# A change to a kernel

A Trainium2 kernel in Tile. Each change is traced through the code before it is run; then its result is given, and at the end why.

## The inputs

From the reference program:

~~~python
D_MODEL = 1024
BATCH = 1
SEQ = 512
DEPTH = 2
SSM_GROUP_CH = 16
SSM_GROUPS = D_MODEL // 32
SSM_WIDTH = SSM_GROUPS * SSM_GROUP_CH
SSM_STATE = 64
DT_MIN = 1e-3
DT_MAX = 1e-1
EIG_CLIP = 1e-4
HEAD_DIM = 64
ATTN_HEADS = D_MODEL // 128
ATTN_WIDTH = ATTN_HEADS * HEAD_DIM
Q_BLOCK = 128
N_IN = SSM_WIDTH + 3 * ATTN_WIDTH + ATTN_HEADS + 2 * D_MODEL
D_FF = ((8 * D_MODEL + 3 * 256 - 1) // (3 * 256)) * 256
N_MOD = 6
RMS_EPS = 1e-6
kernel_name = "hybrid_s5_fox_gated_block"
_drawn_inputs = setup_inputs
def setup_inputs(seed: int = 0) -> dict:
    key = jax.random.key(seed)
    ks = jax.random.split(key, 32)
    f32 = jnp.float32
    nrm = lambda k, shape, s: jax.random.normal(k, shape, f32) * s
    L, D, G, P, H = DEPTH, D_MODEL, SSM_GROUPS, SSM_STATE, SSM_GROUP_CH
    lam_im0 = jnp.pi * jnp.arange(P, dtype=f32)
    return {
        "x": nrm(ks[0], (BATCH, SEQ, D), 1.0),
        "c": nrm(ks[1], (BATCH, D), 1.0),
        "w_ada": nrm(ks[2], (L, D, N_MOD * D), 0.5 * D ** -0.5),
        "b_ada": nrm(ks[3], (L, N_MOD * D), 0.02),
        "g_pre_mix": 1.0 + nrm(ks[4], (L, D), 0.02),
        "g_post_mix": 1.0 + nrm(ks[5], (L, D), 0.02),
        "g_pre_ffn": 1.0 + nrm(ks[6], (L, D), 0.02),
        "g_post_ffn": 1.0 + nrm(ks[7], (L, D), 0.02),
        "w_in": nrm(ks[8], (L, D, N_IN), D ** -0.5),
        "lam_re": -0.5 + nrm(ks[9], (L, G, P), 0.01),
        "lam_im": lam_im0 + nrm(ks[10], (L, G, P), 0.01),
        "log_dt": jax.random.uniform(ks[11], (L, G), f32, math.log(DT_MIN), math.log(DT_MAX)),
        "b_re": nrm(ks[12], (L, G, P, H), (2 * H) ** -0.5),
        "b_im": nrm(ks[13], (L, G, P, H), (2 * H) ** -0.5),
        "c_re": nrm(ks[14], (L, G, H, P), (2 * P) ** -0.5),
        "c_im": nrm(ks[15], (L, G, H, P), (2 * P) ** -0.5),
        "d_skip": nrm(ks[16], (L, SSM_WIDTH), 1.0),
        "w_glu": nrm(ks[17], (L, SSM_WIDTH, SSM_WIDTH), SSM_WIDTH ** -0.5),
        "b_glu": nrm(ks[18], (L, SSM_WIDTH), 0.02),
        "b_f": jax.random.uniform(ks[19], (L, ATTN_HEADS), f32, 1.0, 5.0),
        "w_pa": nrm(ks[20], (L, SSM_WIDTH, D), SSM_WIDTH ** -0.5),
        "w_pb": nrm(ks[21], (L, ATTN_WIDTH, D), ATTN_WIDTH ** -0.5),
        "w_o": nrm(ks[22], (L, D, D), D ** -0.5),
        "w_ffn_gate": nrm(ks[23], (L, D, D_FF), D ** -0.5),
        "w_ffn_up": nrm(ks[24], (L, D, D_FF), D ** -0.5),
        "w_ffn_down": nrm(ks[25], (L, D_FF, D), D_FF ** -0.5),
    }
def setup_inputs(seed=0):
    import zlib
    import numpy as np
    out = dict(_drawn_inputs(seed))
    spreads = {}
    factors = {'g_pre_mix': 5.599,
     'g_post_mix': 6.293,
     'g_pre_ffn': 5.119,
     'g_post_ffn': 6.879,
     'lam_re': 64.0,
     'lam_im': 11.197,
     'log_dt': 15.536,
     'b_re': 20.527,
     'b_im': 20.955,
     'c_re': 20.299,
     'c_im': 18.779,
     'b_glu': 8.0}
    for name, (base, spread) in spreads.items():
        noise = np.random.default_rng([zlib.crc32(name.encode()), seed]).standard_normal(out[name].shape)
        drawn = base * np.exp(spread * noise) if base else spread * noise
        out[name] = __import__('jax').numpy.asarray(drawn.astype(out[name].dtype))
    for name, factor in factors.items():
        out[name] = (out[name] * factor).astype(out[name].dtype)
    return out
~~~

## The kernel

This version passes the check below. Parts that the changes do not touch are left out, as marked.

~~~python
import contextlib
import numpy as np
import concourse.bacc as bacc
import concourse.bass as bass
import concourse.tile as tile
from concourse import mybir
from concourse.bass_utils import run_bass_kernel_spmd
from concourse.masks import make_causal_mask, make_identity
F32 = mybir.dt.float32
F32R = mybir.dt.float32r
BF16 = mybir.dt.bfloat16
I32 = mybir.dt.int32
# ... lines 13 to 15 left out
L, S, D, FF = 2, 512, 1024, 2816
KT = D // 128
FT = FF // 128
H = 8
# ... lines 20 to 35 stand in the diff
        for e in list(self.side):
            if e[0] <= self.t:
                self.step(e)
    def wait(self, cond):
        while not cond():
            e = min(self.side, key=lambda e: e[0])
            self.t = max(self.t, e[0])
            self.step(e)
    def run(self, jobs, look=11.0, ring=3):
        i, ahead, held, got = 0, 0.0, 0, []
        for k, (cost, (_, n), prep, body) in enumerate(jobs):
            while i < len(jobs) and (i <= k or (ahead < look and held + jobs[i][1][0] <= ring)):
                c, (m, _), p, _ = jobs[i]
                got.append(p() if p else None)
                ahead += c
                held += m
                i += 1
            body(got.pop(0))
            ahead -= cost
            held -= n
            self.poll()
# ... lines 57 to 63 stand in the diff
        if kw.get("tile_position", (0, 0))[1]:
            W.t += 0.025
        else:
            W.t += n / 2400 * (1 if rhs.dtype != F32 else 2 if kw.get("is_transpose") else 4)
    with contextlib.ExitStack() as ctx:
        ctx.enter_context(tc.manual_schedule(engines={mybir.EngineType.PE}))
        cp = ctx.enter_context(tc.tile_pool(name="cp", bufs=1))
        wp = ctx.enter_context(tc.tile_pool(name="wp", bufs=2))
        bp = ctx.enter_context(tc.tile_pool(name="bp", bufs=1))
        qp = ctx.enter_context(tc.tile_pool(name="qp", bufs=11))
        tp = ctx.enter_context(tc.tile_pool(name="tp", bufs=4))
        sp = ctx.enter_context(tc.tile_pool(name="sp", bufs=4))
        pg = ctx.enter_context(tc.tile_pool(name="pg", bufs=4, space=PSUM))
        ps = ctx.enter_context(tc.tile_pool(name="ps", bufs=2, space=PSUM))
        def slot(i, dt=F32, name="b", shape=(128, 4, 512)):
            return bp.tile(list(shape), dt, tag=f"slot{i}", name=name)
        def quad(shape=(128, 2, 512), dt=F32, name="p"):
            return qp.tile(list(shape), dt, tag="quad", name=name)
        def tmp(shape=(128, 512), dt=F32, name="t"):
            return tp.tile(list(shape), dt, tag="tmp", name=name)
# ... lines 84 to 87 left out
        def gps(name="gp"):
            return pg.tile([128, 512], F32, tag="g", name=name)
# ... lines 90 to 92 left out
            return ps.tile([128, 512], F32, tag="s", name=name)
        xT = cp.tile([128, KT, S], F32, name="xT")
        vec = cp.tile([128, L, NV], F32, name="vec")
        lam = cp.tile([128, 3, L * NP], F32, name="lam")
# ... lines 97 to 104 stand in the diff
        identb = cp.tile([128, 128], BF16, name="identb")
        make_identity(nc, identb)
        maskb = cp.tile([128, 128], BF16, name="maskb")
# ... lines 108 to 115 stand in the diff
        modg = cp.tile([128, L, 4, 8], F32, name="modg")
        hbg = cp.tile([128, L, 4], F32, name="hbg")
        v.tensor_scalar(hbg, vec[:, :, VBG:VBG + 4], 0.5, None, ALU.mult)
        have = set()
        def derive(l, m, c0, c1):
            sl = mod[:, l, 8 * m + c0:8 * m + c1]
            def gv(at):
                return vec[:, l, at + c0:at + c1]
            if m == 1:
                v.scalar_tensor_tensor(modg[:, l, 0, c0:c1], sl, 1.0, gv(VG1), ALU.add, ALU.mult)
            elif m == 4:
                v.scalar_tensor_tensor(modg[:, l, 2, c0:c1], sl, 1.0, gv(VG3), ALU.add, ALU.mult)
# ... lines 128 to 133 left out
        def ada_first(q):
            p = mps("adap")
            for kh in range(2):
                w = slot(4 + (2 * q + kh) % 6, name="aw0", shape=(128, 4, 4, 128))
                nc.sync.dma_start(w, a["w_ada0"][q, kh])
                wv = w.rearrange("p k m (j i) -> p k j m i", j=4)
                for k in range(4):
                    kt = 4 * kh + k
                    for j in range(4):
                        mm(p[32 * j:32 * j + 32, 0:128], cond[:, kt:kt + 1].to_broadcast([128, 32]),
                           wv[:, k, j], start=(kt == 0), stop=(kt == KT - 1), tile_position=(0, 32 * j))
            tr = tmp([128, 2, 2, 32], name="adat")
            v.transpose(tr.rearrange("p a b c -> p (a b c)"), p[:, 0:128])
            for m in range(2):
                c0, c1 = 2 * q, 2 * q + 2
                v.tensor_tensor(mod[:, 0, 8 * m + c0:8 * m + c1], tr[:, m, :, 0],
                                vec[:, 0, 8 * m + c0:8 * m + c1], ALU.add)
                derive(0, m, c0, c1)
        def ada_later(ns, pace):
            for n in ns:
                l, m = divmod(n, 6)
                for hf in range(2):
                    acc = sp.tile([128, 512], F32, tag="acc", name="acc", bufs=1)
                    for q in range(4):
                        w = wp.tile([128, 1024], F32, tag="wraw", name="aw", bufs=3)
                        nc.sync.dma_start(w, a["w_ada"][n - 2, hf, q])
                        for i in range(2):
# ... lines 161 to 164 left out
                            else:
                                v.scalar_tensor_tensor(acc, wk, cond[:, kt:kt + 1], acc, ALU.mult, ALU.add)
                        yield pace if q < 3 else pace + 2.0
                    p = aps("adap")
                    av = acc.rearrange("p (m j i) -> p m j i", m=4, j=4)
                    for j in range(4):
                        mm(p[32 * j:32 * j + 32, 0:128], ones, av[:, :, j, :], start=True, stop=True,
                           tile_position=(0, 32 * j))
                    tr = tmp([128, 128], name="adat")
                    v.transpose(tr, p[:, 0:128])
                    c0, c1 = 4 * hf, 4 * hf + 4
                    v.tensor_tensor(mod[:, l, 8 * m + c0:8 * m + c1],
# ... lines 177 to 191 stand in the diff
        def at_slot(i):
            t = slot(i, F32R, "kept", (128, 2, 1024))
            return t[:, 0], t[:, 1]
        ALL = slice(0, 512)
        HALF = (slice(0, 256), slice(256, 512))
        def gemm(p, w, xs, kts, off=0, first=True, last=True, cs=ALL):
            hi, lo = w
            n = len(kts)
            for i, kt in enumerate(kts):
                c = off + 128 * i
                xh, xl = (x[:, cs] for x in xs(kt))
                mm(p[:, cs], hi[:, c:c + 128], xh, start=(first and i == 0), stop=False)
# ... lines 204 to 212 left out
        def rms_sums(sqs, n):
            nt = n // 128
            p = mps("ssp")
            for t in range(nt):
                for i, sq in enumerate(sqs):
                    mm(p[:, t:t + 1], sq[:, 128 * t:128 * t + 128], ones[:, 0:1],
                       start=(i == 0), stop=(i == len(sqs) - 1))
                    W.t += 0.2
            m, y, t1, t2 = (sp.tile([128, nt], F32, tag=x, name=x, bufs=2) for x in ("nm", "ny", "nt", "nu"))
            yi = sp.tile([128, nt], I32, tag="nyi", name="nyi", bufs=2)
            v.tensor_scalar(m, p[:, 0:nt], 1.0 / D, 1e-6, ALU.mult, ALU.add)
            v.tensor_scalar(yi, m.bitcast(I32), 1, None, ALU.arith_shift_right)
            v.tensor_scalar(yi, yi, -1, 0x5f3759df, ALU.mult, ALU.add)
            g0 = yi.bitcast(F32)
            v.tensor_tensor(t1, g0, g0, ALU.mult)
            v.tensor_tensor(t1, t1, m, ALU.mult)
            v.scalar_tensor_tensor(t2, t1, -10.0 / 3, t1, ALU.add, ALU.mult)
            v.scalar_tensor_tensor(y, t2, 5.0, g0, ALU.add, ALU.mult)
            v.scalar_tensor_tensor(t1, y, 0.375 * 0.375, y, ALU.mult, ALU.mult)
            v.tensor_tensor(t1, t1, m, ALU.mult)
            v.scalar_tensor_tensor(y, t1, -3.0, y, ALU.add, ALU.mult)
            f = -0.5 * 0.375
            return y, f
        def rms_bcast(yf, n):
            y, f = yf
            q = mps("rbp")
            for t in range(n // 128):
                mm(q[:, 128 * t:128 * t + 128], y[:, t:t + 1].to_broadcast([128, 128]), ident,
                   start=True, stop=True)
            rb = half("rb") if n == 256 else tmp(name="rb")
            sc.mul(rb, q[:, 0:n], f)
# ... lines 244 to 255 stand in the diff
        def h_pair(l, which, hs, rb, j, cs):
            gi, si = (0, 0) if which == 0 else (2, 24)
            n = cs.stop - cs.start
            if n > 256:
                w = [tmp([128, n], name="hw") for _ in range(2)]
                for i in range(2):
                    v.tensor_tensor(w[i], xT[:, 2 * j + i, cs], rb, ALU.mult)
            else:
                t = ch("hw")
                w = [t[:, 0], t[:, 1]]
                v.tensor_tensor(t, xT[:, 2 * j:2 * j + 2, cs], rb.unsqueeze(1).to_broadcast([128, 2, n]), ALU.mult)
            hi, lo = (x[j // 2][:, 2 * (j % 2):2 * (j % 2) + 2, cs] for x in hs)
            for i in range(2):
                k = 2 * j + i
                v.tensor_scalar(w[i], w[i], modg[:, l, gi, k:k + 1], mod[:, l, si + k:si + k + 1],
                                ALU.mult, ALU.add)
# ... lines 272 to 278 stand in the diff
        class Next:
            def __init__(self, r):
                self.r, self.hs, self.made = r, None, [0, 0]
            def ready(self, hf, j=4):
                W.wait(lambda: self.made[hf] >= j)
# ... lines 284 to 290 stand in the diff
            if not last:
                sq = ch("sq")
            for j in range(4):
                t = ys[j // 2][:, 2 * (j % 2):2 * (j % 2) + 2, cs]
                xs = xT[:, 2 * j:2 * j + 2, cs]
# ... lines 296 to 299 left out
                elif j == 0:
                    sc.activation(sq, xs, AF.Square)
                else:
                    t = ch("sqt")
                    sc.activation(t, xs, AF.Square)
# ... lines 305 to 312 stand in the diff
                nxt.hs = new_h(nxt.r)
            nl, nw = (l, 1) if which == 0 else (l + 1, 0)
            need = {(nl, 3 * nw), (nl, 3 * nw + 1)}
            while not need <= have:
                yield 1.0
            for j in range(4):
                h_pair(nl, nw, nxt.hs, rb, j, cs)
                nxt.made[hf] = j + 1
                yield 1.9
        def y_tile(l, which, ys, acc, p, m, k, cs):
            gi = 1 if which == 0 else 3
# ... lines 324 to 334 stand in the diff
        def sm():
            t, n = bank
            bank[1] = n + 1
            return t[n % 64 // 32][:, n % 32]
# ... lines 339 to 342 left out
        def TS(x, s1, op0, s2=None, op1=None):
            o = sm()
            if op1 is None:
# ... lines 346 to 371 left out
        def cmul(xr, xi, yr, yi):
            re = TT(TT(xr, yr, ALU.mult), TT(xi, yi, ALU.mult), ALU.subtract)
            im = TT(TT(xr, yi, ALU.mult), TT(xi, yr, ALU.mult), ALU.add)
# ... lines 375 to 386 left out
        def ssm_small():
# ... lines 388 to 406 left out
            sq = held[:, 4]
# ... lines 408 to 419 left out
            c0 = TS(p, 1.0, ALU.add)
# ... lines 421 to 427 left out
            for k, (x, y) in ((1, (0, 0)), (2, (1, 0)), (3, (1, 1))):
                re, im = cmul(lp[x][0], lp[x][1], lp[y][0], lp[y][1])
# ... lines 430 to 441 left out
            re, im = cmul(br, lp[0][1], gr, gi)
# ... lines 443 to 456 left out
        def rotate(e, tab, ph, n, npr):
            sh = [128, 2, npr, n]
            pb = [x.unsqueeze(1).unsqueeze(3).to_broadcast(sh) for x in ph]
            xy = quad([128, 2, 2, npr, n], name="rt")
            x, y = xy[:, 0], xy[:, 1]
            src = tab[:, :, :, 0:n]
            e.tensor_tensor(x, src, pb[0], ALU.mult)
            e.tensor_tensor(y, src, pb[1], ALU.mult)
            e.tensor_tensor(tab[:, 0, :, n:2 * n], x[:, 0], y[:, 1], ALU.subtract)
            e.tensor_tensor(tab[:, 1, :, n:2 * n], x[:, 1], y[:, 0], ALU.add)
        def ssm_quarter(l, q, st):
            ps4 = slice(NP * l + 4 * q, NP * l + 4 * q + 4)
            C = quad([128, 1024], name="C")
            bc = C[:, 0:256].rearrange("p (k a b) -> p k a b", k=4, a=4)
# ... lines 471 to 477 stand in the diff
            def pmul(e, w, pw, pn, n, re, im, k0):
                sh = [128, 4, n, 16]
                wb = [w[:, i].unsqueeze(2).to_broadcast(sh) for i in range(2)]
                pb = [x[:, ps4].unsqueeze(3).to_broadcast(sh) for x in pw]
                qb = [x[:, ps4].unsqueeze(3).to_broadcast(sh) for x in pn]
                xy = quad([128, 4, 4, n, 16], name="pm")
# ... lines 484 to 503 left out
            G = quad([128, 2, 4, 4, 2, 16], name="G")
# ... lines 505 to 510 left out
            T = quad([128, 2, 4, 128], name="T")
# ... lines 512 to 514 left out
            yield WAIT["b"]
            blt = quad([128, 2, 4, 128], name="blt")
            for i in range(2):
                p = mps("bltp")
                for j in range(4):
                    mm(p[:, 128 * j:128 * j + 128], B[:, i, j].rearrange("p a b c -> p (a b c)"),
                       ident, is_transpose=True, start=True, stop=True)
# ... lines 522 to 543 stand in the diff
            S_ = []
            for i in range(2):
                p = aps("sp")
                for j in range(4):
                    mm(p[:, 128 * j:128 * j + 128], blt[:, i, j], U[:, 4 * q + j], start=True, stop=True)
                S_.append(p)
            tq = [T[:, i].rearrange("p a b -> p (a b)") for i in range(2)]
            w, x = quad(name="w"), quad(name="rx")
# ... lines 552 to 595 left out
        def u_chunks(st, un, u_slot):
            U = slot(u_slot, name="U", shape=(128, NP, 128))
            for q in range(4):
                p = mps("utp")
                for j in range(4):
                    mm(p[:, 128 * j:128 * j + 128], un[:, 4 * q + j].rearrange("p a b -> p (a b)"),
                       ident, is_transpose=True, start=True, stop=True)
# ... lines 603 to 608 left out
        def job(cost, n, prep, body):
            jobs.append((cost, (n, n) if isinstance(n, int) else n, prep, body))
# ... lines 611 to 649 left out
        def forget(l, st, fw):
            p = gps("fp")
            for kt in range(KT):
                xh, xl = st["hx"](kt)
                mm(p, fw[:, kt], xh, start=(kt == 0), stop=False)
                mm(p, fw[:, kt], xl, start=False, stop=(kt == KT - 1))
            fa, fb, fc = (tmp([8, 512], name=n) for n in ("fa", "fb", "fc"))
            sc.activation(fb, p[32:40, :], AF.Identity, bias=vec[32:40, l, VBF:VBF + 1])
            v.tensor_tensor(fa, p[0:8, :], fb, ALU.add)
            v.scalar_tensor_tensor(fb, fa, -1.0, fa, ALU.mult, ALU.max)
            sc.activation(fb, fb, AF.Exp, scale=-1.0)
            sc.activation(fb, fb, AF.Ln, bias=1.0)
            v.tensor_scalar(fa, fa, 0.0, None, ALU.min)
# ... lines 663 to 672 stand in the diff
            v.tensor_tensor(fw[:, :, 32:40], fraw, fw[:, :, 0:8].bitcast(F32), ALU.subtract)
            return fw
        def attention(st):
            qs, ks, vs = st["q"], st["k"], st["v"]
# ... lines 677 to 699 stand in the diff
                    g.tensor_scalar(sx[:, e, 0:n], sx[:, e, 0:n], rr, 0.0, ALU.mult, ALU.add)
                return sx
            def turn(i, sx):
                n = 128 * (i + 1)
                pt = quad(name="pt")
                for e in range(2):
                    tps = mps("tps")
                    for j in range(i + 1):
                        mm(tps[:, 128 * j:128 * j + 128], sx[:, e, 128 * j:128 * j + 128], ident,
                           is_transpose=True, start=True, stop=True)
                    sc.copy(pt[:, e, 0:n], tps[:, 0:n])
                return pt
            def output(hp, i, pt):
                if i == 0:
                    ah.append(quad(dt=F32R, name="ah"))
                o = gps("ops")
                for j in range(i + 1):
                    for e in range(2):
                        h = 2 * hp + e
                        mm(o[64 * e:64 * e + 64, 0:128], vs[:, j, 64 * h:64 * h + 64],
                           pt[:, e, 128 * j:128 * j + 128], start=(j == 0), stop=(j == i),
                           tile_position=(0, 64 * e))
                cs = slice(128 * i, 128 * i + 128)
                split_x(ah[hp][:, 0, cs], ah[hp][:, 1, cs], o[:, 0:128])
            todo = [(hp, i) for hp in range(H // 2) for i in range(4)]
# ... lines 725 to 753 stand in the diff
                def body(w, m=m):
                    p = gps("qkp")
                    gemm(p, w, st["hx"], range(KT))
                    qk_evac(st, m, p, ALL)
                job(5.2, 1, lambda m=m: unit(qk_src(l, m)), body)
            def v_evac(p):
                st["v"] = slot(R[6], name="v")
                for t in range(4):
                    sc.copy(st["v"][:, t], p[t])
            tok_jobs(a["w_v"][l], st, lambda x, t: x[:, 128 * t:128 * t + 128], v_evac)
            job(3.5, 0, lambda: f_weights(l), lambda fw: forget(l, st, fw))
            ma = []
            def ga_body(w, m):
# ... lines 767 to 769 left out
                if m >= 4:
                    ma.append(tp.tile([128, 512], F32, tag="ch", name="ma", bufs=4))
# ... lines 772 to 777 left out
            def glu(ws):
# ... lines 779 to 782 left out
                for kt in range(4):
                    W.wait(lambda: st["nz"] > kt)
# ... lines 785 to 793 left out
                for m in range(4):
                    t = tmp(name="glu")
                    sc.activation(t, p[m], AF.Tanh, bias=hbg[:, l, m:m + 1], scale=0.5)
                    v.scalar_tensor_tensor(t, t, 1.0, z[:, m], ALU.add, ALU.mult)
                    sc.mul(yh[m], t, 0.5)
                    v.scalar_tensor_tensor(yl[m], t, 0.5, yh[m].bitcast(F32), ALU.mult, ALU.subtract)
                st["glu"] = True
            job(10.4, 2, lambda: [unit(a["w_glu"][l, i]) for i in range(2)], glu)
            def pa_body(w, m0):
                for i in range(2):
                    p = gps("pap")
# ... lines 805 to 810 stand in the diff
                    t = slot(R[8 + m // 4], name="sg")
                    sgs.extend(t[:, i] for i in range(4))
                p = gps("gbp")
                gemm(p, w, st["hx"], range(KT))
                sc.activation(sgs[m], p, AF.Tanh, scale=0.5)
            for m in range(KT):
                job(5.2, 1, lambda m=m: unit(a["w_gb"][l, m]), lambda w, m=m: gb_body(w, m))
                if m == 0:
                    for i in range(4):
                        job(5.2, 1, lambda i=i: unit(a["w_pa"][l, i]), lambda w, i=i: pa_body(w, 2 * i))
            ms = []
            def pb_body(w, m0):
                W.wait(lambda: "att" in st)
# ... lines 824 to 827 left out
                for m in (m0, m0 + 1):
# ... lines 829 to 833 left out
                    hi, lo = kpair(ms)(m)
                    sc.mul(hi, t, 0.5)
                    v.scalar_tensor_tensor(lo, t, 0.5, hi.bitcast(F32), ALU.mult, ALU.subtract)
            for i in range(4):
                job(5.2, 1, lambda i=i: unit(a["w_pb"][l, i]), lambda w, i=i: pb_body(w, 2 * i))
            o_st = {}
            def wo_end(p, hf, m, k, end):
                y_tile(l, 0, o_st["y"], o_st["acc"], p, m, k, HALF[hf])
                if end:
                    W.add(finish(l, 0, o_st["y"], o_st["acc"], hf, nxt), WAIT["y"])
# ... lines 844 to 851 stand in the diff
                        o_st[m] = ws[m]
                        gemm(p[m], [x[:, 128 * k0:] for x in ws[m]], kpair(ms), range(k0, k1),
                             first=(k0 == 0), last=(k1 == KT), cs=HALF[0])
                for m in range(4):
                    wo_end(p[m], 0, m, m, False)
            def wo_body(w, hf, m, k, end):
                if hf == 0:
                    o_st[m] = w
                p = gps("wop")
# ... lines 861 to 867 stand in the diff
            for k, m in enumerate((1, 0, 5, 3, 2, 6, 4, 7)):
                job(2.6, 0, None, lambda _, k=k, m=m: wo_body(None, 1, m, k, k == 7))
        def ffn_jobs(l, R, prev, nxt):
            act = {}
# ... lines 872 to 881 stand in the diff
                sc.activation(t, pa[:, cs], AF.Silu)
                return t
            def joined(f, t, pb, cs):
                t2 = tmp([128, cs.stop - cs.start], name="actf")
# ... lines 886 to 888 left out
            def pair_first(ws, hf):
                cs = HALF[hf]
                if hf == 0:
                    kept[0], kept[1] = ws[0:2], ws[2:4]
# ... lines 893 to 895 left out
                for j in range(4):
# ... lines 897 to 902 left out
                    W.poll()
                for f in range(2):
                    joined(f, silu(p[f][0], cs), p[f][1], cs)
            def one(f, ws, cs):
                pa = gps("gtp")
                gemm(pa, ws[0], hx, range(KT), cs=cs)
                t = silu(pa, cs)
                pb = gps("upp")
                gemm(pb, ws[1], hx, range(KT), cs=cs)
                joined(f, t, pb, cs)
# ... lines 913 to 928 stand in the diff
            def gate(w, f):
                p = gps("gtp")
                gemm(p, w, hx, range(KT))
                box[f] = silu(p, ALL)
                if f == 6 and l == 0:
                    W.add(ada_later(range(5, 12), 3.6))
            def up(w, f):
                new_act(f)
                p = gps("upp")
                gemm(p, w, hx, range(KT))
                joined(f, box.pop(f), p, ALL)
            d_st = {}
            def ax(kt):
                return act[kt][:, 0], act[kt][:, 1]
            def d_unit(m, k0, k1, at=None):
                return unit(a["w_down"][l, m, :, 128 * k0:128 * k1], 128 * (k1 - k0), at=at)
            def down_first(w, m):
                if m == 0:
                    d_st["y"] = [slot(R[4 + j], name="y") for j in range(2)]
# ... lines 948 to 954 stand in the diff
                        job(5.2, 1, lambda m=m: d_unit(m, 0, 8), lambda w, m=m: down_first(w, m))
                job(5.2, 1, lambda f=f: unit(a["w_up"][l, f]), lambda w, f=f: up(w, f))
            cuts = [(8, 15), (15, 22)]
# ... lines 958 to 964 stand in the diff
                gemm(box["p"], w, ax, range(k0, k1), first=(i == 0), last=(i == 1), cs=cs)
                if i == 1:
                    y_tile(l, 1, d_st["y"], d_st["acc"], box["p"], m, k, cs)
            for m in range(4):
                for i in range(2):
                    job(4.5, 1, lambda m=m, i=i: d_unit(m, *cuts[i]), lambda w, m=m, i=i: down(w, m, i, m, ALL))
# ... lines 971 to 984 left out
        def first_jobs(l, R, prev, st):
# ... lines 986 to 1000 left out
            def body(w, hf, m):
# ... lines 1002 to 1005 left out
                p = gps("qkp")
                gemm(p, kept[m], st["hx"], range(KT), cs=HALF[hf])
                qk_evac(st, m, p, HALF[hf])
            def w_unit(m):
                return unit(qk_src(l, m), at=at_slot(R[m]) if m > 5 else None if m == 2 else at_quads(), lo_eng=g)
            for hf in range(2):
                job(10.4, ((1, 0), (0, 1))[hf], None if hf else lambda: [w_unit(m) for m in range(4)],
                    lambda ws, hf=hf: first4(ws, hf))
                for m in range(4, 8):
# ... lines 1015 to 1038 stand in the diff
        done = 0
        for l in range(L):
            if l:
                st = {"hx": lambda kt, n=nxt: kpair(n.hs)(kt)}
                first_jobs(l, R, nxt, st)
                done = 8
            nxt = Next(R[6:10])
            mix_jobs(l, R, st, done, nxt)
            prev, nxt = nxt, Next(R[6:10])
            ffn_jobs(l, R, prev, nxt)
            R = R[6:10] + R[0:6]
        W.run(jobs)
        W.wait(lambda: not W.side)
def pack(inp):
# ... lines 1053 to 1084 left out
    o["w_o"] = tiles(f["w_o"])
# ... lines 1086 to 1088 left out
    vec = np.zeros((128, L, NV), np.float32)
    def cols(at, w):
        n = w.shape[1] // 128
        vec[:, :, at:at + n] = w.reshape(L, n, 128).transpose(2, 0, 1)
    cols(VB_ADA, f["b_ada"])
    cols(VG1, f["g_pre_mix"])
    cols(VG2, f["g_post_mix"])
    cols(VG3, f["g_pre_ffn"])
# ... lines 1097 to 1105 stand in the diff
        w = np.moveaxis(w, (2, 3), (0, 1))
        return w.reshape((128,) + w.shape[2:])
    ld = np.broadcast_to(f["log_dt"][:, :, None], (L, 32, 64))
    o["lam"] = np.ascontiguousarray(
        np.stack([gs(f["lam_re"]), gs(f["lam_im"]), gs(ld)], 1).reshape(128, 3, L * NP))
    bc = [gs(f["b_re"]), gs(f["b_im"]), gs(f["c_re"].transpose(0, 1, 3, 2)), gs(f["c_im"].transpose(0, 1, 3, 2))]
    bc = np.stack(bc, 2).reshape(128, L, 4, 4, 4, 16).transpose(0, 1, 3, 2, 4, 5)
    o["bc"] = np.ascontiguousarray(bc)
# ... lines 1114 to 1128 left out
~~~

## The check

Each version is built for the chip and then run in the instruction-level simulator with its race detector on. The run must end, and the outputs must be finite and agree with the reference within bounds. A version can fail by a data race, a semaphore race, a deadlock, NaN or inf, wrong values, a read of memory that it has not written, or a refusal by the build. The simulator fills memory that was never written with NaN and refuses most reads of bytes that still belong to an earlier tile. Tile gives a tile its slot at its first write; tiles of one tag take their slots in the order in which the code first writes them, while other ready work may be reordered; a deadlock over slots is found when the kernel is built.

## Change 1, to the kernel above

~~~diff
--- before.py
+++ after.py
@@ -20,16 +20,18 @@
 NP = 16
 ROUND = 12582912.0
 VB_ADA, VG1, VG2, VG3, VG4, VBG, VBF, VD = 0, 48, 56, 64, 72, 80, 84, 85
-NV = 101
+NV = 89
 class Weave:
-    def __init__(self):
+    def __init__(self, tc):
+        self.tc = tc
         self.t = 0.0
         self.side = []
-    def add(self, gen, delay=0.0):
-        self.side.append([self.t + delay, gen])
+    def add(self, gen, delay=0.0, lift=0):
+        self.side.append([self.t + delay, gen, lift])
     def step(self, e):
         try:
-            e[0] = self.t + next(e[1])
+            with self.tc.high_priority(offset=e[2]) if e[2] else contextlib.nullcontext():
+                e[0] = self.t + next(e[1])
         except StopIteration:
             self.side.remove(e)
     def poll(self):
@@ -57,7 +59,7 @@
 def trunk(tc, a, out, dbg=None):
     nc = tc.nc
     v, g, sc, te = nc.vector, nc.gpsimd, nc.scalar, nc.tensor
-    W = Weave()
+    W = Weave(tc)
     def mm(o, lhsT, rhs, **kw):
         te.matmul(o, lhsT, rhs, **kw)
         n = rhs.free_size()
@@ -97,8 +99,8 @@
         cc = cp.tile([128, KT], F32, name="cc")
         nc.sync.dma_start(cc, a["c"])
         nc.sync.dma_start(lam, a["lam"])
-        nc.sync.dma_start(xT[:, 0:4], a["x"][:, 0:4])
-        nc.sync.dma_start(xT[:, 4:8], a["x"][:, 4:8])
+        for j in range(4):
+            nc.sync.dma_start(xT[:, 2 * j:2 * j + 2], a["x"][:, 2 * j:2 * j + 2])
         nc.sync.dma_start(vec, a["vec"])
         ident = cp.tile([128, 128], F32, name="ident")
         make_identity(nc, ident)
@@ -108,8 +110,10 @@
         make_causal_mask(nc, maskb, 1e30)
         ones = cp.tile([128, 32], F32, name="ones")
         g.memset(ones, 1.0)
-        zero = cp.tile([128, 96], F32, name="zero")
-        g.memset(zero, 0.0)
+        eye4 = cp.tile([128, 128], F32, name="eye4")
+        g.memset(eye4, 0.0)
+        for j in range(4):
+            g.tensor_copy(eye4[32 * j:32 * j + 32, 0:32], ident[32 * j:32 * j + 32, 32 * j:32 * j + 32])
         cond = cp.tile([128, KT], F32, name="cond")
         sc.activation(cond, cc, AF.Silu)
         mod = cp.tile([128, L, 48], F32, name="mod")
@@ -177,15 +181,18 @@
                                     tr.rearrange("p (m r) -> p m r", r=32)[:, :, 0],
                                     vec[:, l, 8 * m + c0:8 * m + c1], ALU.add)
                     derive(l, m, c0, c1)
-        def unit(src, n=1024, at=None, lo_eng=None):
+        def unit(src, n=1024, at=None, lo_eng=None, pin=False):
             raw = wp.tile([128, 1024], F32, tag="wraw", name="wraw", bufs=3)
             nc.sync.dma_start(raw[:, 0:n], src)
             if at is None:
                 w = wp.tile([128, 2, 1024], F32R, tag="wpair", name="wpair", bufs=3)
                 at = w[:, 0], w[:, 1]
             hi, lo = (x[:, 0:n] for x in at)
-            sc.copy(hi, raw[:, 0:n])
-            (lo_eng or v).tensor_tensor(lo, raw[:, 0:n], hi.bitcast(F32), ALU.subtract)
+            i = sc.copy(hi, raw[:, 0:n])
+            j = (lo_eng or v).tensor_tensor(lo, raw[:, 0:n], hi.bitcast(F32), ALU.subtract)
+            if pin:
+                tc.keep_in_program_order(i)
+                tc.keep_in_program_order(j)
             return hi, lo
         def at_quads():
             return quad([128, 1024], F32R, "khi"), quad([128, 1024], F32R, "klo")
@@ -244,12 +251,12 @@
             return rb
         def add_sq(acc, src, k, e=None):
             n = src.shape[-1]
-            if k < 2:
-                sc.activation(acc[k], src, AF.Square)
+            if k == 0:
+                sc.activation(acc, src, AF.Square)
             else:
                 t = half("sqt") if n == 256 else tmp(name="sqt")
                 sc.activation(t, src, AF.Square)
-                (e or g).tensor_tensor(acc[k % 2], acc[k % 2], t, ALU.add)
+                (e or g).tensor_tensor(acc, acc, t, ALU.add)
         def new_h(r):
             t = [slot(i, F32R, "h") for i in r]
             return [t[0], t[2]], [t[1], t[3]]
@@ -272,7 +279,8 @@
             if n > 256:
                 for i in range(2):
                     sc.copy(hi[:, i], w[i])
-                    v.tensor_tensor(lo[:, i], w[i], hi[:, i].bitcast(F32), ALU.subtract)
+                    ins = v.tensor_tensor(lo[:, i], w[i], hi[:, i].bitcast(F32), ALU.subtract)
+                return ins.ins
             else:
                 sc.copy(hi, t)
                 v.tensor_tensor(lo, t, hi.bitcast(F32), ALU.subtract)
@@ -284,7 +292,8 @@
         def finish(l, which, ys, acc, hf, nxt):
             cs = HALF[hf]
             last = (l, which) == (L - 1, 1)
-            yf = rms_sums([x[:, cs] for x in acc], 256)
+            with tc.high_priority(offset=300):
+                yf = rms_sums([acc[:, cs]], 256)
             yield 3.0
             rb = rms_bcast(yf, 256)
             rb2 = rb.unsqueeze(1).to_broadcast([128, 2, 256])
@@ -305,8 +314,10 @@
                     v.tensor_tensor(sq, sq, t, ALU.add)
             if last:
                 return
+            v.tensor_tensor(sq[:, 0], sq[:, 0], sq[:, 1], ALU.add)
             yield WAIT["f"]
-            yf = rms_sums([sq[:, 0], sq[:, 1]], 256)
+            with tc.high_priority(offset=300):
+                yf = rms_sums([sq[:, 0]], 256)
             yield 3.0
             rb = rms_bcast(yf, 256)
             if nxt.hs is None:
@@ -324,11 +335,11 @@
             if which:
                 o = ys[m // 4][:, m % 4, cs]
                 v.tensor_tensor(o, p[:, cs], o, ALU.add)
-                add_sq([x[:, cs] for x in acc], o, k, v if cs is not ALL else None)
+                add_sq(acc[:, cs], o, k, v if cs is not ALL else None)
                 sc.activation(o, o, AF.Copy, scale=modg[:, l, gi, m:m + 1])
                 return
             sc.activation(ys[m // 4][:, m % 4, cs], p[:, cs], AF.Copy, scale=modg[:, l, gi, m:m + 1])
-            add_sq([x[:, cs] for x in acc], p[:, cs], k, v if k > 5 else None)
+            add_sq(acc[:, cs], p[:, cs], k, v if k > 5 else None)
         def small(name):
             return cp.tile([128, L * NP], F32, name=name)
         bank = []
@@ -471,7 +482,7 @@
             b0 = C[:, 256:512].rearrange("p (k a g b) -> p k a g b", k=2, a=4, g=2)
             cxy = C[:, 512:768].rearrange("p (i k a b) -> p i k a b", i=2, k=2, a=4)
             cf = C[:, 768:896].rearrange("p (k a b) -> p k a b", k=2, a=4)
-            g.dma_start(bc, a["bc"][:, l, q])
+            nc.sync.dma_start(bc, a["bc"][:, l, q])
             def halves(tile, k0, k1):
                 for h in range(2):
                     yield slice(64 * h, 64 * h + 64), tile[64 * h:64 * h + 64, :, k0:k1, h, :]
@@ -522,22 +533,18 @@
                 sc.copy(blt[:, i].rearrange("p a b -> p (a b)"), p)
             yield WAIT["g"]
             M = quad([128, 2, 4, 128], name="M")
+            g.memset(M[:, 0], 0.0)
             p = mps("mtp")
-            for j in range(4):
-                c0 = 128 * j
-                for i in range(1, 4):
-                    mm(p[32 * i:32 * i + 32, c0:c0 + 32 * i], zero[:, 0:32], zero[:, 0:32 * i],
-                       start=True, stop=True, tile_position=(0, 32 * i))
-                for im in range(2):
-                    for i in range(4):
-                        mm(p[32 * i:32 * i + 32, c0 + 32 * i:c0 + 128],
-                           b0[:, im, j].rearrange("p b c -> p (b c)"),
-                           G[:, im, j, 0:4 - i].rearrange("p a b c -> p (a b c)"),
-                           start=(im == 0), stop=(im == 1), tile_position=(0, 32 * i))
-            for j in range(4):
-                at = VD + 4 * q + j
-                v.scalar_tensor_tensor(M[:, 0, j], ident, vec[:, l, at:at + 1], p[:, 128 * j:128 * j + 128],
-                                       ALU.mult, ALU.add)
+            for im in range(2):
+                for j in range(4):
+                    mm(p[32 * j:32 * j + 32, 0:128], b0[:, im, j].rearrange("p b c -> p (b c)"),
+                       G[:, im, j].rearrange("p a b c -> p (a b c)"), start=(im == 0), stop=(im == 1),
+                       tile_position=(0, 32 * j))
+            row = C[:, 896:1024]
+            v.scalar_tensor_tensor(row, eye4, vec[:, l, VD + q:VD + q + 1], p[:, 0:128], ALU.mult, ALU.add)
+            for r in range(4):
+                for j in range(4):
+                    sc.copy(M[32 * r:32 * r + 32, 0, j, 32 * r:128], row[32 * j:32 * j + 32, 0:128 - 32 * r])
             while "U" not in st:
                 yield 0.5
             U = st["U"]
@@ -663,10 +670,10 @@
             v.tensor_tensor(fa, fa, fb, ALU.subtract)
             v.tensor_tensor_scan(fc, ones[0:8, 0:1].to_broadcast([8, 512]), fa, 0.0, ALU.mult, ALU.add)
             st["cum"] = tc.dram_tile([8, 512], F32, name=f"cumd{l}")
-            g.dma_start(st["cum"], fc)
+            nc.sync.dma_start(st["cum"], fc)
         def f_weights(l):
             fraw = sp.tile([128, KT, 8], F32, tag="fraw", name="fraw", bufs=1)
-            g.dma_start(fraw, a["w_f"][l])
+            nc.sync.dma_start(fraw, a["w_f"][l])
             fw = wp.tile([128, KT, 128], F32R, tag="wraw", name="fw", bufs=3)
             g.memset(fw.bitcast(F32), 0.0)
             sc.copy(fw[:, :, 0:8], fraw)
@@ -677,23 +684,38 @@
             ah = st["ah"] = []
             cbs = {}
             def decay(hp):
-                cb = cbs[hp] = quad(name="cb")
+                cb = cbs[hp] = [tmp(name="cb") for _ in range(2)]
                 for e in range(2):
-                    g.dma_start(cb[:, e], st["cum"][2 * hp + e:2 * hp + e + 1, :].to_broadcast([128, 512]))
+                    nc.sync.dma_start(cb[e], st["cum"][2 * hp + e:2 * hp + e + 1, :].to_broadcast([128, 512]))
+            qk_of = {}
+            def split_heads(hp):
+                qq, kk = quad(dt=F32R, name="qq"), quad(dt=F32R, name="kk")
+                kl, kh = ks[:, hp].bitcast(F32R), tmp(name="kh", dt=F32R)
+                sc.copy(kh, ks[:, hp])
+                v.tensor_tensor(kl, ks[:, hp], kh.bitcast(F32), ALU.subtract)
+                for e in range(2):
+                    own, other = (slice(64 * x, 64 * x + 64) for x in (e, 1 - e))
+                    sc.copy(qq[own, e], qs[own, hp])
+                    v.tensor_tensor(qq[other, e], qs[own, hp], qq[own, e].bitcast(F32), ALU.subtract)
+                    sc.copy(kk[own, e], kh[own].bitcast(F32))
+                    g.tensor_copy(kk[other, e], kh[own])
+                qk_of[hp] = qq, kk, kl
             def scores(hp, i):
                 n = 128 * (i + 1)
                 cb = cbs[hp]
+                qq, kk, kl = qk_of[hp]
                 sx = quad(name="sx")
                 ss = [aps("sps") for _ in range(2)]
+                w, cs = max(n, 256), slice(128 * i, 128 * i + 128)
                 for e in range(2):
-                    rows = slice(64 * e, 64 * e + 64)
-                    mm(ss[e][:, 0:n], qs[rows, hp, 128 * i:128 * i + 128], ks[rows, hp, 0:n], start=True, stop=False,
-                       tile_position=(64 * e, 0))
+                    own = slice(64 * e, 64 * e + 64)
+                    mm(ss[e][:, 0:w], qq[:, e, cs], kk[:, e, 0:w], start=True, stop=False)
+                    mm(ss[e][:, 0:w], qq[own, e, cs], kl[own, 0:w], start=False, stop=False)
                 for e in range(2):
                     s = ss[e]
                     mm(s[:, n - 128:n], identb, maskb, start=False, stop=True)
                     mn, rs, rr = (sp.tile([128, 1], F32, tag=t, name=t) for t in ("mn", "rs", "rr"))
-                    v.tensor_tensor_reduce(sx[:, e, 0:n], s[:, 0:n], cb[:, e, 0:n], 1.0, 3.0e38,
+                    v.tensor_tensor_reduce(sx[:, e, 0:n], s[:, 0:n], cb[e][:, 0:n], 1.0, 3.0e38,
                                            ALU.add, ALU.min, mn)
                     sc.activation(sx[:, e, 0:n], sx[:, e, 0:n], AF.Exp, scale=-1.0, bias=mn, accum_out=rs)
                     v.reciprocal(rr, rs)
@@ -725,29 +747,36 @@
             todo.reverse()
             ts, os_ = [], []
             free = W.t
+            coming = None
             decay(0)
+            split_heads(0)
             yield 4.0
             while todo or ts or os_:
                 now = W.t
+                deep = 2 if "pa" in st else 1
+                if coming and (deep > 1 or todo[-1][0] == coming == 1):
+                    decay(coming)
+                    split_heads(coming)
+                    free, coming = max(free, now + WAIT["h"]), None
                 if os_ and os_[0][0] <= now and "glu" in st:
                     _, b, pt = os_.pop(0)
                     output(*b, pt)
-                elif ts and ts[0][0] <= now and len(os_) < 2:
+                elif ts and ts[0][0] <= now and len(os_) < deep:
                     _, b, sx = ts.pop(0)
                     pt = turn(b[1], sx)
                     os_.append((W.t + WAIT["o"], b, pt))
-                elif todo and free <= now and len(ts) < 2:
+                elif todo and todo[-1][0] in qk_of and free <= now and len(ts) < 2:
                     b = todo.pop()
                     sx = scores(*b)
                     ts.append((W.t + WAIT["t"] + 0.4 * b[1], b, sx))
                     free = W.t + WAIT["s"]
-                    if b[1] == 2 and b[0] < 3:
-                        decay(b[0] + 1)
+                    if b[1] >= 2 and b[0] < 3 and b[0] + 1 not in qk_of:
+                        coming = b[0] + 1
                 else:
-                    due = [x[0] for x in os_[:1]] + [x[0] for x in ts[:1] if len(os_) < 2]
+                    due = [x[0] for x in os_[:1]] + [x[0] for x in ts[:1] if len(os_) < deep]
                     if todo and len(ts) < 2:
                         due.append(free)
-                    yield max(min(due) - now, 0.2)
+                    yield max(min(due) - now, 0.2) if due else 0.2
             st["att"] = True
         def mix_jobs(l, R, st, done, nxt):
             for m in range(done, 8):
@@ -805,6 +834,8 @@
                     gemm(p, w, lambda kt: (yh[kt], yl[kt]), range(4), off=512 * i)
                     o = ma[m0 + i]
                     v.scalar_tensor_tensor(o, o, 1.0, p, ALU.add, ALU.mult)
+                if m0 == 6:
+                    st["pa"] = True
             sgs = []
             def gb_body(w, m):
                 if m % 4 == 0:
@@ -844,8 +875,7 @@
             def wo_four(ws):
                 W.wait(lambda: (l, 2) in have)
                 o_st["y"] = [slot(R[4 + i], name="y") for i in range(2)]
-                t = quad(name="sq")
-                o_st["acc"] = t[:, 0], t[:, 1]
+                o_st["acc"] = tmp(name="sq")
                 p = [gps("wop") for _ in range(4)]
                 for k0, k1 in ((0, 6), (6, 8)):
                     for m in range(4):
@@ -861,7 +891,8 @@
                 gemm(p, o_st[m], kpair(ms), range(KT), cs=HALF[hf])
                 wo_end(p, hf, m, k, end)
             def wo_unit(m):
-                return unit(a["w_o"][l, m], at=at_slot(R[{0: 6, 2: 8, 5: 7, 6: 9}[m]]) if m in (0, 2, 5, 6) else at_quads(), lo_eng=g)
+                return unit(a["w_o"][l, m], at=at_slot(R[{0: 6, 2: 8, 5: 7, 6: 9}[m]]) if m in (0, 2, 5, 6) else at_quads(),
+                            lo_eng=g if m in (1, 3) else v)
             job(10.4, 0, lambda: [wo_unit(m) for m in range(4)], wo_four)
             for m in range(4, 8):
                 job(2.6, 0, lambda m=m: wo_unit(m), lambda w, m=m: wo_body(w, 0, m, m, m == 7))
@@ -872,10 +903,12 @@
             def hx(kt):
                 return kpair(prev.hs)(kt)
             def new_act(f):
-                if f >= 16:
+                if f == 4 or f >= 16:
                     act[f] = quad(dt=F32R, name="act")
-                elif f % 2 == 0:
-                    t = slot(R[f % 8 // 2], F32R, "act", (128, 2, 2, 512))
+                    return
+                n = f if f < 4 else f - 1 if f < 8 else f - 8
+                if n % 2 == 0:
+                    t = slot(R[n // 2], F32R, "act", (128, 2, 2, 512))
                     act[f], act[f + 1] = t[:, 0], t[:, 1]
             def silu(pa, cs):
                 t = tmp([128, cs.stop - cs.start], name="sil")
@@ -913,16 +946,20 @@
             def kept_one(f, ws, hf):
                 if hf == 0:
                     kept[f] = ws
+                    if f == 4:
+                        new_act(f)
                 one(f, kept[f], HALF[hf])
             def gu(f, at):
-                return [unit(a[w][l, f], at=at[i]() if at[i] else None, lo_eng=g)
+                return [unit(a[w][l, f], at=at[i]() if at[i] else None, lo_eng=(g, v)[i])
                         for i, w in enumerate(("w_gate", "w_up"))]
             def in_r(i):
                 return lambda: at_slot(R[i])
             job(10.4, (1, 0), lambda: gu(0, [at_quads, at_quads]) + gu(1, [at_quads, None]), lambda ws: pair_first(ws, 0))
+            job(5.2, (2, 0), lambda: gu(4, [None, None]), lambda ws: kept_one(4, ws, 0))
             job(5.2, 0, lambda: gu(2, [at_quads, at_quads]), lambda ws: kept_one(2, ws, 0))
             job(5.2, 0, lambda: gu(3, [in_r(2), in_r(3)]), lambda ws: kept_one(3, ws, 0))
             job(10.4, (0, 1), None, lambda _: pair_first(None, 1))
+            job(5.2, (0, 2), None, lambda _: kept_one(4, None, 1))
             job(5.2, 0, None, lambda _: kept_one(2, None, 1))
             job(5.2, 0, None, lambda _: kept_one(3, None, 1))
             box = {}
@@ -948,7 +985,7 @@
                 p = gps("dnp")
                 gemm(p, w, ax, range(8))
                 sc.copy(d_st["y"][m // 4][:, m % 4], p)
-            for f in range(4, FT):
+            for f in range(5, FT):
                 job(5.2, 1, lambda f=f: unit(a["w_gate"][l, f]), lambda w, f=f: gate(w, f))
                 if f == 8:
                     for m in range(KT):
@@ -958,7 +995,7 @@
             def down(w, m, i, k, cs):
                 if (m, i) == (0, 0):
                     W.wait(lambda: (l, 5) in have)
-                    d_st["acc"] = [tmp(name="sq") for _ in range(2)]
+                    d_st["acc"] = tmp(name="sq")
                 if i == 0:
                     box["p"] = gps("dnp")
                 k0, k1 = cuts[i]
@@ -1015,24 +1052,40 @@
                     job(2.6, 0, None if hf else lambda m=m: w_unit(m), lambda w, hf=hf, m=m: body(w, hf, m))
             job(0.0, 0, None, lambda _: start_ssm(l, R, st))
             tok_jobs(a["w_u"][l], st, chunk_cols, lambda p: u_done(st, R, p))
-        WAIT = {"y": 2.0, "f": 7.5, "b": 9.0, "g": 2.0, "x": 12.0, "z": 1.8, "s": 1.5, "t": 2.8, "o": 2.2}
+        WARM = [34]
+        SSMQ = 0
+        WAIT = {"h": 6.0, "y": 2.0, "f": 7.5, "b": 9.0, "g": 2.0, "x": 12.0, "z": 1.8, "s": 4.2, "t": 3.2, "o": 2.2}
         R = list(range(10))
         st = {}
+        p = gps("warm")
+        for _ in range(WARM[0]):
+            mm(p[:, 0:128], ident, ident, start=True, stop=True)
         acc = [tmp(name="sq") for _ in range(2)]
         for k in range(KT):
-            add_sq(acc, xT[:, k], k, v)
-        rb = rms_bcast(rms_sums(acc, 512), 512)
+            e = k % 2
+            t = acc[e] if k < 2 else tmp(name="sqt")
+            if e and k < 7:
+                v.tensor_tensor(t, xT[:, k], xT[:, k], ALU.mult)
+            else:
+                sc.activation(t, xT[:, k], AF.Square)
+            if k >= 2:
+                v.tensor_tensor(acc[e], acc[e], t, ALU.add)
+        v.tensor_tensor(acc[0], acc[0], acc[1], ALU.add)
+        yf = rms_sums(acc[0:1], 512)
+        ada_first(0)
+        rb = rms_bcast(yf, 512)
         hs = new_h(R[0:4])
         st["hx"] = kpair(hs)
         pu = [gps("tokp") for _ in range(4)]
-        ada_first(0)
         for q in range(4):
-            h_pair(0, 0, hs, rb, q, ALL)
-            w = unit(a["w_u"][0, q])
+            ins = h_pair(0, 0, hs, rb, q, ALL)
+            if q == SSMQ:
+                with tc.issue_after(ins):
+                    ssm_small()
+            w = unit(a["w_u"][0, q], lo_eng=g)
             if q < 3:
                 ada_first(q + 1)
             tok_part(pu, w, st["hx"], q, chunk_cols)
-        ssm_small()
         u_done(st, R, pu)
         start_ssm(0, R, st)
         st["q"], st["k"] = slot(R[4], name="q"), slot(R[5], name="k")
@@ -1097,9 +1150,7 @@
     cols(VG4, f["g_post_ffn"])
     cols(VBG, f["b_glu"])
     vec[32:40, :, VBF] = f["b_f"].T
-    d = f["d_skip"].reshape(L, NP, 32).transpose(2, 0, 1)
-    for j in range(4):
-        vec[32 * j:32 * j + 32, :, VD:VD + NP] = d
+    cols(VD, f["d_skip"])
     o["vec"] = vec
     def gs(w):
         w = w.reshape((L, NP, 2, 64) + w.shape[3:])
~~~

### Trace

1. Hunks in order.
- `NV` 101 to 89; `Weave` takes `tc` and a `lift`, 0 in every printed `W.add`.
- `xT` loads in four DMAs; `zero` gives way to `eye4` [128,128].
- `unit` gains `pin`; `add_sq` uses one accumulator; `h_pair` returns an instruction; `finish` pre-adds `sq`.
- `bc`, `cum`, `fraw`, `cb` DMAs move from GpSimd to SP.
- `M` is built from a [128,128] PSUM product, `row = C[:, 896:1024]` and 16 ScalarE copies.
- Attention: `cb` moves to tag `tmp`; new `split_heads` (quads `qq`, `kk`, tmp `kh`, in-place `kl`); scores in F32R; new `deep`/`coming` loop.
- `o_st["acc"]`, `d_st["acc"]` become one `tmp` tile each.
- FFN: f=4 joins the half jobs; `new_act` remaps slots.
- Prologue: warm matmuls into `gps("warm")`, squares split over engines, `ssm_small` moved into q=0; `cols(VD, d_skip)`.

2. `vec`. `d_skip` is 512 wide, so `cols` fills columns 85..88 and `NV = 89` fits. Partition p of column `VD+q` holds channel 128q+p, which is pair 4q+j at p=32j+r. The `NP*32` channels of the old layout map to the same numbers.

3. `eye4`. Memset, then `eye4[32j:32j+32, 0:32]` gets the diagonal block of `ident`. Source and destination share partitions. Result: row 32j+r has a 1 at column r, columns 32..127 are zero. The Trainium skill, "GPSIMD Engine Reference", warns that Pool cores are unordered across partitions; here each core rewrites its own partitions, and Tile adds the waits.

4. `M`. Old block i of pair j: `p[32i.., c0+32i:c0+128] = b0ᵀ·G[0:4-i]`, plus d on the diagonal. New: quadrant j holds `b0_jᵀ·G_j[0:4]`, 128 columns; `row` adds d at columns 0..31. The copy puts `row[32j.., 0:128-32r]` at `M[32r.., 0, j, 32r:128]`: r=0 width 128, r=3 width 32 at columns 96..127. The diagonal element (32r+x, 32r+x) comes from row column x, carrying d. Equal to the old content; the lower part comes from `g.memset(M[:, 0], 0.0)`. Do four groups in one bank clear each other? The Trainium skill, "PSUM — Partial Sum Buffer", says `first_mm` clears only the written quadrants; j=0..3 are four quadrants. `C[:, 896:1024]` lies past `cf` (768:896) and is written before it is read. Starts are 0/32/64/96 with 32 partitions.

5. `split_heads`. `kh` = rounded k; `kl` overwrites `ks[:, hp]` with k−kh, elementwise in place, after the copy. For e=0: `qq[0:64,0]` = hi q, `qq[64:128,0]` = lo q, both inputs starting at partition 0. For e=1 both inputs start at 64, output at 0. `kk[:, e]` is meant to hold kh of head e in both halves. Then `qqᵀkk` = (qh+ql)·kh and the second matmul adds qh·kl, with both operands at partition 64e. Each hp is split once: `coming` is set only if `b[0]+1 not in qk_of`, and cleared on use.

6. Legality of `g.tensor_copy(kk[other, e], kh[own])`: GpSimd reads partitions 0..63 and writes 64..127, F32R to F32R. Core k serves partitions 16k..16k+15 for ordinary work, which raises a question about a shifted output. The Trainium skill does not say whether the build refuses this. It stays open as a possible refusal, not shown by the printed lines.

7. Scores in PSUM. i=0: n=128, w=256; start writes columns 0..255, the second matmul adds there, the mask adds on 0..127. Columns 128..255 are written and unread. i=3: w=512, one bank. `ss[0]` and `ss[1]` are separate tiles, live together, so within one `scores` call the row tiles 0 and 64 do not share a bank; the reduce on `s` follows the mask matmul by data dependence.

8. Tag `tmp` (4 slots). Can `cb` and `kh` block it? `kh` dies inside `split_heads`. `cb[hp]` (2 slots) lives until `scores(hp, 3)`. Trip: `scores(0,2)` sets `coming=1`. With deep=1 the condition `todo[-1][0] == coming == 1` is false until (0,3) is popped, so `cb[0]` has its last reader emitted before `decay(1)`. For `coming`=2 the split needs `"pa"`; then after `scores(1,2)` or (1,3) the new pair and `kh` are made. Worst case: after `scores(2,2)`, `cb[2]` live (2) + `cb[3]` (2) = 4, and `kh` is a fifth. `kh` is first written by `sc.copy(kh, ks[:, 3])`, needing a slot that only `scores(2,3)` frees.

9. Does `scores(2,3)` depend on anything behind that copy? Order emitted: `scores(2,2)`, next loop trip `coming=3`, deep=2: `decay(3)`, `split_heads(3)`, then later `scores(2,3)`. `cb[2]` is released after the DVE reduces of (2,3) for e=0 and e=1. These need only the PE matmuls on `qk_of[2]`, `sx`, banks `ss` and `mn` slots. Only PE is under `manual_schedule`; ScalarE and DVE work may be reordered. PE work emitted between: main jobs, `turn`, `output`. After `"pa"`, main jobs are `gb_body` m=1..7, with `gps` evacuated by a Tanh into `sgs`, no `tmp` in the printed lines. `turn` uses `mps` and quad `pt`. So the matmuls of (2,3) reach PE without a later `tmp` tile; reduce e=0 frees `cb[2][0]`, and `kh` proceeds. The quad `sx` of (2,3) is first written after `qq`, `kk` in code order. `qq` is written by `sc.copy(qq[own,e], qs..)`, free of `kh`. `kk` is first written by `sc.copy(kk[own, 0], kh[own])`, which needs `kh`.

10. Step 9 closed too early. Tag `quad` is first written in code order: `qq`(3), `kk`(3), then `sx`(2,3). `sx` is the output of the reduce that reads `cb[2][0]`. Chain: reduce (2,3) waits for `sx`'s slot, which comes after `kk`(3)'s first write, which reads `kh`, which is fifth in tag `tmp` after `cb[3][0]`, `cb[3][1]`, and needs `cb[2][0]` or `[1]` released, which needs reduce (2,3). That is a cycle, provided the split for hp=3 is emitted before `scores(2,3)`.

11. Is that order certain? (2,x) needs `2 in qk_of`, which needs `deep > 1`, so `"pa"` is set and stays set. `scores(2,2)` has `b[1] >= 2`, `b[0] < 3`, 3 not in `qk_of`: `coming = 3`. The next `while` trip tests `coming` first and runs `decay(3)`, `split_heads(3)` before any pop. `todo` still holds (2,3). `tp` has `bufs=4` and `tmp` gives no override: 2+2+1 = 5 > 4. The order holds on every emission schedule.

12. Remaining places. `new_act`: f=0,2 give R0,R1; f=5 (n=4) R2 for 5,6; f=7 (n=6) R3 for `act[7]`, `act[8]`; f=8 (n=0) reassigns `act[8]`, `act[9]` to R0, after `up(7)`; index 4 is a quad made in `kept_one`. `wpair`: 1+2 = 3 held, `gate(5)` preps after releases by the ring count. Prologue: `acc` 2 + `sqt` fits; `adat` and `rb` follow. The warm bank is never read. `ssm_small`'s body is left out. The `cum` write and reads on SP are ordered through the DRAM tile.

13. Weighing. The arithmetic changes agree with the old code. The slot cycle of steps 10 and 11 follows from printed lines and is found at build. The GpSimd shifted copy is only a possible refusal and ranks second. Reordering that lets `kh` or `sx` jump the queue is excluded by the per-tag write order. Forecast: a slot deadlock.

Verdict before the run: it deadlocks (chance of passing: 22 in 100).

### Result

The version deadlocked.

~~~text
DeadlockException: Deadlock detected!
Tile kh_3101 (needed by I-3102, InstTensorCopy from kernel.py::694) is waiting for a slot of tag 'tmp' of pool 'tp' (bufs=4); all of that tag's slots are held by cb_2883, cb_2884, cb_3095, cb_3096.
Tile wpair_3209 (needed by I-3210, InstTensorCopy from kernel.py::191) is waiting for a slot of tag 'wpair' (without tag= or offset=, a tile's tag is its name) of pool 'wp' (bufs=3); all of that tag's slots are held by wpair_2971, wpair_3047, wpair_3134.
Tile wraw_3465 (needed by I-3466, InstDMACopy from kernel.py::186) is waiting for a slot of tag 'wraw' (without tag= or offset=, a tile's tag is its name) of pool 'wp' (bufs=3); all of that tag's slots are held by wraw_3207, wraw_3315, wraw_3391.
If the tiles on a line above must be live at the same time, raise bufs= for their tag or give some of them another tag.
  line 1175, in kernel: with tile.TileContext(nc) as tc:
~~~

## Trying a fix

Steps 8, 10 and 11 found it: `kh_3101` is the fifth tile of tag `tmp`, behind old pair `cb_2883`, `cb_2884` and new pair `cb_3095`, `cb_3096`. The old pair's last reduce comes later. The `wpair` and `wraw` lines are likely stalls behind it.

~~~diff
--- before.py
+++ after.py
@@ -756,7 +756,8 @@
                 deep = 2 if "pa" in st else 1
                 if coming and (deep > 1 or todo[-1][0] == coming == 1):
-                    decay(coming)
                     split_heads(coming)
                     free, coming = max(free, now + WAIT["h"]), None
+                if todo and todo[-1][0] in qk_of and todo[-1][0] not in cbs:
+                    decay(todo[-1][0])
                 if os_ and os_[0][0] <= now and "glu" in st:
                     _, b, pt = os_.pop(0)
~~~

The split stays early, but the next `cb` pair is requested only after the last scores of the old pair are emitted. An early split then needs 2+1 of 4 `tmp` slots, leaving one for a side job's `adat`; merely swapping the two calls would leave four `cb` tiles blocking it. Tag `quad` peaks at 4+3+2+2 = 11, exactly its count. Left-out users of it, or a value fault hidden by the deadlock, remain the main risks. Chance of passing: 77 in 100.

The patched version was refused by the build.

~~~text
DOES NOT COMPILE: [INTERNAL_ERROR] [NCC_INLA001] Unhandled exception with message: === BIR verification failed ===
Reason: Instruction output is consumed by FP32r matmult I-2272 but is not rounded to FP32r
Instruction: I-1348
Opcode: TensorCopy
Instruction Source: (TensorCopy: I-1348)Source Kernel "kernel:"File "kernel.py",line 650
Output index: 0
Argument AP:
Access Pattern: [[2048,128],[1,512]]
Offset: 0
Memory Location: {k_815}@SB<0,87488>(128x8192)#Internal DebugInfo: <k_815||[128, 4, 512]>
[cut]
~~~

### A second try, on top of the first

The first patch worked: the slot deadlock is gone and a fault that it hid shows. The build refuses F32R matmul I-2272 because I-1348, a TensorCopy at left-out line 650, writes 512 columns of `k_815` unrounded; the message is cut after its first frames. `k_815` is likely the tile behind `ks`. `split_heads` sets `kl` to `ks[:, hp].bitcast(F32R)` and subtracts in place, so the second matmul of `scores` reads bytes with an F32 writer as well as a rounded one; the later rounded write did not satisfy the verifier. All F32R operands need tiles written only as F32R. A separate `kl` beside the stacked copies would cost 2 KiB more per head pair. Packed high and low halves of q and k exactly fill the existing `qq` and `kk` and need neither `kh` nor cross-partition copies.

~~~diff
--- before.py
+++ after.py
@@ -691,18 +691,12 @@
             def split_heads(hp):
                 qq, kk = quad(dt=F32R, name="qq"), quad(dt=F32R, name="kk")
-                kl, kh = ks[:, hp].bitcast(F32R), tmp(name="kh", dt=F32R)
-                sc.copy(kh, ks[:, hp])
-                v.tensor_tensor(kl, ks[:, hp], kh.bitcast(F32), ALU.subtract)
-                for e in range(2):
-                    own, other = (slice(64 * x, 64 * x + 64) for x in (e, 1 - e))
-                    sc.copy(qq[own, e], qs[own, hp])
-                    v.tensor_tensor(qq[other, e], qs[own, hp], qq[own, e].bitcast(F32), ALU.subtract)
-                    sc.copy(kk[own, e], kh[own].bitcast(F32))
-                    g.tensor_copy(kk[other, e], kh[own])
-                qk_of[hp] = qq, kk, kl
+                for o, x in ((qq, qs), (kk, ks)):
+                    sc.copy(o[:, 0], x[:, hp])
+                    v.tensor_tensor(o[:, 1], x[:, hp], o[:, 0].bitcast(F32), ALU.subtract)
+                qk_of[hp] = qq, kk
             def scores(hp, i):
                 n = 128 * (i + 1)
                 cb = cbs[hp]
-                qq, kk, kl = qk_of[hp]
+                qq, kk = qk_of[hp]
                 sx = quad(name="sx")
                 ss = [aps("sps") for _ in range(2)]
@@ -710,6 +704,7 @@
                 for e in range(2):
                     own = slice(64 * e, 64 * e + 64)
-                    mm(ss[e][:, 0:w], qq[:, e, cs], kk[:, e, 0:w], start=True, stop=False)
-                    mm(ss[e][:, 0:w], qq[own, e, cs], kl[own, 0:w], start=False, stop=False)
+                    mm(ss[e][:, 0:w], qq[own, 0, cs], kk[own, 0, 0:w], start=True, stop=False)
+                    mm(ss[e][:, 0:w], qq[own, 1, cs], kk[own, 0, 0:w], start=False, stop=False)
+                    mm(ss[e][:, 0:w], qq[own, 0, cs], kk[own, 1, 0:w], start=False, stop=False)
                 for e in range(2):
                     s = ss[e]
~~~

Every F32R score operand now comes from a tile written only as F32R, and the same three products qh·kh, ql·kh and qh·kl are summed. The quad count stays at 11 and `tmp` loses `kh`. Each head takes three matmuls over 64 rows in place of two, all F32R and at least 256 columns wide, into its own bank. The risks are another refusal behind this one, and values or races that have not yet been simulated. Chance of passing: 76 in 100.

The patched version passed the check.

The run confirms both repairs together in the simulator, though not on a chip. They cure both faults. The second cause's "need tiles written only as F32R" is too broad: `fw` is zeroed by `g.memset(fw.bitcast(F32), 0.0)` and passes. Given up are the stacked contraction, with three score matmuls per head in place of two, and the earlier `cb` load.

## Why change 1 failed

Two rules decide the case. By the check's rule, tiles of one tag are first written in code order, so no reordering lets `sx` or `kh` pass an earlier tile of its tag. Before the change each `cb` was one quad and `kh` did not exist, so tag `tmp` held nothing from one head pair to the next.

The second rule comes from the build's verifier: the output of a compute instruction other than a memset that an F32R matmul consumes must be rounded to F32R. A bitcast of `ks` does not meet it for data that was first written as F32. Before the change the score matmuls read `qs` and `ks` directly as F32, so the rule did not apply to them.

On a chip. The build stops while the instructions are being ordered, so no program exists and nothing reaches a chip.

The trace in hindsight. Steps 8, 10 and 11 decided the deadlock. Step 9's "reduce e=0 frees `cb[2][0]`, and `kh` proceeds" was false, since that reduce cannot get `sx`; step 10 withdrew it. Step 5 followed the arithmetic of the in-place `kl` but did not ask which dtype the earlier writer of those bytes had, and step 13 named no such risk; the first try's run brought it out. The patched version drops the line `g.tensor_copy(kk[other, e], kh[own])` that step 6 doubted. Step 3's "each core rewrites its own partitions" was false: in a Pool compute instruction the cores are counted from the start partition of the operand, so for j above 0 the copies into `eye4` run on other cores than the memset of the same rows, and only the waits order the two. Step 6 counted the cores in the same way. The pass bears out steps 2 and 4, the contents of `eye4` in step 3, and the bank use of step 7 with three products in place of two. Step 12 left `ssm_small` open because its lines are left out.

To carry over. When tiles move into a small tag in a kernel that prefetches the next stage, count the tag's live tiles at the point where old and new stage overlap, in emitted order. Then check whether the freeing reader writes a tile of another tag that queues behind a write needing the extra slot. When a matmul operand becomes F32R through a bitcast, check also how each earlier writer of those bytes wrote them.
